# A change to a kernel

A Trainium2 kernel in Tile. Each change is traced through the code before it is run; then its result is given, and at the end why.

## The inputs

From the reference program:

~~~python
D_MODEL = 2048
BATCH = 1
SEQ = 128
DEPTH = 1
DEC_BATCH = 1
DEC_SEQ = 512
PAST_LEN = 256
GRID_W = 64
HEAD_DIM = 128
ATTN_WIDTH = D_MODEL // 2
NA_HEADS = ATTN_WIDTH // HEAD_DIM
POOL_WIDTH = D_MODEL - ATTN_WIDTH
POOL_GROUPS = 4
POOL_GROUP_WIDTH = POOL_WIDTH // POOL_GROUPS
POOL_WINDOWS = (2, 4, 8, 16)
MIX_WIDTH = ATTN_WIDTH + POOL_WIDTH
IN_WIDTH = 3 * ATTN_WIDTH + POOL_WIDTH
WIN_R_MAX = 8
WIN_C = 16
STRIP_C = 2 * WIN_C
Q_BLOCK = 128
D_FF = ((8 * D_MODEL + 3 * 256 - 1) // (3 * 256)) * 256
EPS = 1e-6
NEG = -1e30
kernel_name = "hybrid_natten_poolmix_flow_step"
_drawn_inputs = setup_inputs
def setup_inputs(seed: int = 0) -> dict:
    key = jax.random.key(seed)
    ks = jax.random.split(key, 24)
    f32 = jnp.float32
    def nrm(k, shape, scale):
        return jax.random.normal(k, shape, f32) * scale
    def gain(k, shape):
        return 1.0 + 0.05 * jax.random.normal(k, shape, f32)
    return {
        "x_prompt": nrm(ks[0], (BATCH, SEQ, D_MODEL), 1.0),
        "x_sample": nrm(ks[1], (DEC_BATCH, DEC_SEQ, D_MODEL), 1.0),
        "cache_k": nrm(ks[2], (DEC_BATCH, DEPTH, PAST_LEN, NA_HEADS, HEAD_DIM), 1.0),
        "cache_v": nrm(ks[3], (DEC_BATCH, DEPTH, PAST_LEN, NA_HEADS, HEAD_DIM), 1.0),
        "c": nrm(ks[4], (DEC_BATCH, D_MODEL), 1.0),
        "c_ctx": nrm(ks[5], (D_MODEL,), 1.0),
        "w_ada": nrm(ks[6], (DEPTH, D_MODEL, 6 * D_MODEL), 0.5 * D_MODEL ** -0.5),
        "b_ada": nrm(ks[7], (DEPTH, 6 * D_MODEL), 0.02),
        "norm1_g": gain(ks[8], (DEPTH, D_MODEL)),
        "w_in": nrm(ks[9], (DEPTH, D_MODEL, IN_WIDTH), D_MODEL ** -0.5),
        "q_norm_g": gain(ks[10], (DEPTH, HEAD_DIM)),
        "k_norm_g": gain(ks[11], (DEPTH, HEAD_DIM)),
        "rpb": nrm(ks[12], (DEPTH, NA_HEADS, 2 * WIN_R_MAX - 1, 2 * WIN_C - 1), 0.1),
        "w_pool": nrm(ks[13], (DEPTH, POOL_GROUPS, POOL_GROUP_WIDTH, POOL_GROUP_WIDTH), POOL_GROUP_WIDTH ** -0.5),
        "pool_scale": gain(ks[14], (DEPTH, POOL_WIDTH)),
        "out_norm_attn_g": gain(ks[15], (DEPTH, ATTN_WIDTH)),
        "out_norm_pool_g": gain(ks[16], (DEPTH, POOL_WIDTH)),
        "w_out": nrm(ks[17], (DEPTH, MIX_WIDTH, D_MODEL), MIX_WIDTH ** -0.5),
        "norm2_g": gain(ks[18], (DEPTH, D_MODEL)),
        "w_gate": nrm(ks[19], (DEPTH, D_MODEL, D_FF), D_MODEL ** -0.5),
        "w_up": nrm(ks[20], (DEPTH, D_MODEL, D_FF), D_MODEL ** -0.5),
        "w_down": nrm(ks[21], (DEPTH, D_FF, D_MODEL), D_FF ** -0.5),
    }
def setup_inputs(seed=0):
    import zlib
    import numpy as np
    out = dict(_drawn_inputs(seed))
    spreads = {}
    factors = {'q_norm_g': 7.568,
     'rpb': 7.637,
     'pool_scale': 5.6,
     'out_norm_attn_g': 5.533,
     'out_norm_pool_g': 5.673,
     'norm2_g': 4.224}
    for name, (base, spread) in spreads.items():
        noise = np.random.default_rng([zlib.crc32(name.encode()), seed]).standard_normal(out[name].shape)
        drawn = base * np.exp(spread * noise) if base else spread * noise
        out[name] = __import__('jax').numpy.asarray(drawn.astype(out[name].dtype))
    for name, factor in factors.items():
        out[name] = (out[name] * factor).astype(out[name].dtype)
    return out
~~~

## The kernel

This version passes the check below. Parts that the changes do not touch are left out, as marked.

~~~python
from contextlib import ExitStack
from types import SimpleNamespace
import concourse.bass as bass
import concourse.tile as tile
from concourse import mybir
from concourse.masks import make_identity
from concourse._compat import with_exitstack
F32 = mybir.dt.float32
F32R = mybir.dt.float32r
BF16 = mybir.dt.bfloat16
AF = mybir.ActivationFunctionType
ALU = mybir.AluOpType
AX = mybir.AxisListType
ENG = mybir.EngineType
PSUM = bass.MemoryType.PSUM
P = 128
D = 2048
NKT = D // P
NKP = NKT // 2
NT = 5
TOK = NT * P
HB = TOK // 2
HX = HB + 2
SMP = 512
HEADS = 8
DH = 128
AW = 1024
FF = 5632
NPAIR = FF // 256
# ... lines 30 to 35 left out
RPB_H = 15 * 31
RPB_PAD = 16
RW = 265
# ... lines 39 to 42 left out
def tile_hybrid_step(
# ... lines 44 to 52 left out
    w_ada: bass.AP,
# ... lines 54 to 61 left out
    y_prompt: bass.AP,
    y_sample: bass.AP,
    new_k: bass.AP,
    new_v: bass.AP,
):
# ... lines 67 to 71 left out
    def token_ap(sample, prompt, t, c0, cn):
        if t == NT - 1:
            return dram_ap(prompt, c0, [[D, P], [1, cn]])
        return dram_ap(sample, t * 16 * D + c0, [[D, 16], [GRID_W * D, ROWS], [1, cn]])
# ... lines 76 to 80 left out
    const = ctx.enter_context(tc.tile_pool(name="const", bufs=1))
    dram = ctx.enter_context(tc.tile_pool(name="dram", bufs=1, space=bass.MemoryType.DRAM))
    cp = ctx.enter_context(tc.tile_pool(name="cp", bufs=1, side="right", reuse_waits="tile"))
# ... lines 84 to 86 left out
    def c_tile(i):
        return cp.tile([P, 2 * HX], F32, tag=f"c{i}", name=f"c{i}", bufs=1)
    def quarters(tiles, w):
        return [t[:, h * w : h * w + w] for t in tiles for h in range(2)]
# ... lines 91 to 93 left out
    x2_s = dram.tile([NKT, P, TOK], F32, name="x2_s")
    c_s = dram.tile([P, NKT, 32], F32, name="c_s")
    x_s = dram.tile([NKT, P, TOK], F32, name="x_s")
    h2_s = dram.tile([NKT, P, TOK], F32, name="h2_s")
    yh_s = dram.tile([NPAIR, P, 7, HB], F32, name="yh_s")
    yl_s = dram.tile([NPAIR, P, 7, HB], F32, name="yl_s")
# ... lines 100 to 107 left out
    c4 = wp.tile([P, NKT, 32], F32, name="c4")
    nc.vector.memset(c4, 0.0)
    for s, v in ((0, V_C), (1, V_CC)):
        nc.scalar.activation(c4[:, :, s], vec[:, v : v + NKT], AF.Silu)
    nc.sync.dma_start(c_s, c4)
    gs = {1: const.tile([P, NKT, 2], F32, name="gs1"), 2: const.tile([P, NKT, 2], F32, name="gs2")}
    sh = {1: const.tile([P, NKT, 2], F32, name="sh1"), 2: const.tile([P, NKT, 2], F32, name="sh2")}
    gate_c = {2: const.tile([P, NKT, 2], F32, name="g1c"), 5: const.tile([P, NKT, 2], F32, name="g2c")}
    gk = const.tile([P, 2], F32, name="gk")
    nc.vector.tensor_scalar(gk[:, 0:1], vec[:, V_QG : V_QG + 1], DH**-0.5, None, op0=ALU.mult)
    nc.vector.tensor_tensor(gk[:, 1:2], gk[:, 0:1], vec[:, V_KG : V_KG + 1], op=ALU.mult)
    def rstd(out, ss, n, width):
        nc.vector.tensor_scalar(out, ss, 1.0 / width, EPS, op0=ALU.mult, op1=ALU.add)
        nc.gpsimd.tensor_tensor(out, out, nhalf[:, :n], op=ALU.pow)
    def load_k(w, k0, nk, c0, cn, raw):
        nc.sync.dma_start(
            raw.rearrange("p (k n) -> p k n", k=nk),
            w[k0 * P : (k0 + nk) * P, c0 : c0 + cn].rearrange("(k p) n -> p k n", p=P),
        )
        return raw
    def split(raw):
        hi = wp.tile([P, 512], F32R, tag="whi", name="whi", bufs=4)
        lo = wp.tile([P, 512], F32R, tag="wlo", name="wlo", bufs=4)
        nc.scalar.copy(hi, raw)
        nc.gpsimd.tensor_tensor(lo, raw, hi.bitcast(F32), op=ALU.subtract)
        return hi, lo
    def mm3(out, xhi, xlo, whi, wlo, first, last):
        mm(out, lhsT=xhi, rhs=whi, start=first, stop=False)
        mm(out, lhsT=xhi, rhs=wlo, start=False, stop=False)
        mm(out, lhsT=xlo, rhs=whi, start=False, stop=last)
    def finish_mod(which, k0, n, scale, shift, sh_vec, sc_vec):
        v_n = V_N1 if which == 1 else V_N2
        if scale is not None:
            bsc = vec[:, V_BADA + sc_vec * NKT + k0 :][:, :n].unsqueeze(2).broadcast_to([P, n, 2])
            gain = vec[:, v_n + k0 :][:, :n].unsqueeze(2).broadcast_to([P, n, 2])
            dst = gs[which][:, k0 : k0 + n, :]
            nc.vector.tensor_tensor(dst, scale, bsc, op=ALU.add)
            nc.vector.scalar_tensor_tensor(dst, dst, 1.0, gain, op0=ALU.add, op1=ALU.mult)
        if shift is not None:
            bsh = vec[:, V_BADA + sh_vec * NKT + k0 :][:, :n].unsqueeze(2).broadcast_to([P, n, 2])
            nc.vector.tensor_tensor(sh[which][:, k0 : k0 + n, :], shift, bsh, op=ALU.add)
    h_hi = [hp.tile([P, TOK], F32R, name=f"hhi{k}") for k in range(NKT)]
    h_lo = [hp.tile([P, TOK], F32R, name=f"hlo{k}") for k in range(NKT)]
    sp_cm, sp = pool("start")
    pp_cm, pp = pool("start_ps", space=PSUM)
    vacc = [[vc.tile([P, 512], F32, name=f"v{t}{vb}") for vb in range(2)] for t in range(NT)]
# ... lines 154 to 162 stand in the diff
                    w_ada[k * P : (k + nk) * P, c0 : c0 + m].rearrange("(k p) n -> p k n", p=P),
                )
            for kt in range(k, k + nk):
                j = kt % 4
                mm(
                    acc[32 * j : 32 * j + 32, 0 : 2 * m],
                    lhsT=c4[:, kt, :],
                    rhs=raw[:, kt - k, :],
                    start=kt < 4,
                    stop=kt >= NKT - 4,
                    tile_position=(0, 32 * j),
                )
            yield
        au = c_tile(2 + flip)
        nc.scalar.copy(au[:, 0 : 2 * m], acc[:, 0 : 2 * m])
        yield
        tr = pp.tile([P, 512], F32, tag="ada", name="tr", bufs=2)
        for q in range(2 * n):
            nc.tensor.transpose(tr[:, q * P : (q + 1) * P], au[:, q * P : (q + 1) * P], ident)
        red = sp.tile([P, 4, 2], F32, tag="red", name="red", bufs=2)
        nc.vector.tensor_reduce(
            red[:, 0 : 2 * n, :],
            tr[:, 0 : 2 * m].rearrange("p (c j s) -> p c s j", c=2 * n, j=4)[:, :, 0:2, :],
            axis=AX.X,
            op=ALU.add,
        )
        finish_mod(1, k0, n, red[:, 0:n, :], red[:, n : 2 * n, :], 0, 1)
    def turn(kt):
        ps_s = pp.tile([P, 512], F32, tag="tp", name="ps_s")
        ps_p = pp.tile([P, P], F32, tag="tq", name="ps_p")
        for t in range(4):
            nc.tensor.transpose(ps_s[:, t * P : (t + 1) * P], xn[t][:, kt * P : (kt + 1) * P], ident)
        nc.tensor.transpose(ps_p, xn[4][:, kt * P : (kt + 1) * P], ident)
        h = c_tile(kt % 2)[:, 0:TOK]
        hi, lo = h_hi[kt], h_lo[kt]
        for src, s, sl in ((ps_s, 0, slice(0, SMP)), (ps_p, 1, slice(SMP, TOK))):
            g, b = gs[1][:, kt, s : s + 1], sh[1][:, kt, s : s + 1]
            nc.scalar.activation(hi[:, sl], src, AF.Identity, bias=b, scale=g)
            nc.vector.tensor_scalar(h[:, sl], src, g, b, op0=ALU.mult, op1=ALU.add)
        nc.gpsimd.tensor_tensor(lo, h, hi.bitcast(F32), op=ALU.subtract)
    starts = [(0, 1), (1, 1)] + [(k, 2) for k in range(2, NKT, 2)]
    done = [0]
    def ada_stream():
        for b, block in enumerate(starts):
            yield from ada_start(*block, b % 2)
            done[0] = b + 1
    stream = ada_stream()
    def ada_until(b):
        while done[0] < b:
            next(stream, None)
    xn = []
    for t in range(NT):
        xn.append(sp.tile([P, D], F32, name=f"x{t}"))
        nc.sync.dma_start(xn[t], token_ap(x_sample, x_prompt, t, 0, D))
    ada_until(1)
    ss1 = sp.tile([P, NT], F32, name="ss1")
    rs1 = sp.tile([P, NT], F32, name="rs1")
    for t, xt in enumerate(xn):
        junk = wp.tile([P, 1024], F32, tag="raw", name="junk", bufs=3).bitcast(BF16)
        nc.scalar.activation(junk, xt, AF.Square, accum_out=ss1[:, t : t + 1])
        rstd(rs1[:, t : t + 1], ss1[:, t : t + 1], 1, D)
        nc.vector.tensor_scalar(xt, xt, rs1[:, t : t + 1], None, op0=ALU.mult)
    def store_v(vb):
        col = slice(vb * 512, vb * 512 + 512)
        for t in range(NT):
            nc.sync.dma_start(v_s[t * P : (t + 1) * P, col], vacc[t][vb])
# ... lines 229 to 235 stand in the diff
    IN_BLOCKS = [(3 * AW + 256 * i, 2 * HEADS + 2 * i) for i in range(4)]
    for i in range(4):
        IN_BLOCKS += [(256 * i, 2 * i), (AW + 256 * i, HEADS + 2 * i)]
    OUT_K = (4, 5, 6, 7, 0, 1, 2, 3)
    steps = [pair_of(w_in, i, c0) for c0, _ in IN_BLOCKS for i in range(NKP)]
    steps += [pair_of(w_out, i, j * 256) for j in range(8) for i in OUT_K]
    steps += [pair_of(w, i, q * 256) for q in range(NPAIR) for w in (w_gate, w_up) for i in range(NKP)]
    steps += [pair_of(w_down, p, j * 256) for p0, p1 in GROUPS for j in range(8) for p in range(p0, p1)]
    raws, xs = {}, {}
    fetched, summed = set(), set()
    def places(f, a, b):
        v = f[:, a, :]
        part, inner = list(v.ap)
        stride = f[:, 1, :].offset - f[:, 0, :].offset
        return bass.AP(tensor=v.tensor, offset=v.offset, ap=[part, [(b - a) * stride, 2], inner])
    def fetch(s):
        if s < len(steps) and s not in fetched:
            fetched.add(s)
            raws[s] = f = gu.tile([P, 8, P], F32, tag="wf", name="wf", bufs=3)
            nc.sync.dma_start(f[:, 4:8, :].rearrange("p s n -> p (s n)").rearrange("p (k n) -> p k n", k=2), steps[s])
    def sums(s, eng=nc.gpsimd):
        if s < len(steps) and s not in summed:
            summed.add(s)
            f = raws[s]
            tt = lambda o, a, b, op: eng.tensor_tensor(o, a, b, op=op)
            tt(f[:, 0, :], f[:, 7, :], f[:, 5, :], ALU.add)
            tt(f[:, 1, :], f[:, 0, :], f[:, 6, :], ALU.subtract)
            tt(f[:, 2:4, :], places(f, 6, 4), places(f, 7, 1), ALU.subtract)
    def x_hi(s):
        if s in raws and s not in xs:
            hi = gu.tile([P, 7, P], F32R, tag="xhi", name="xhi", bufs=3)
            lo = gu.tile([P, 7, P], F32R, tag="xlo", name="xlo", bufs=3)
            nc.scalar.copy(hi, raws[s][:, 0:7, :])
            xs[s] = hi, lo
    def x_lo(s, eng=nc.vector):
        if s in raws:
            f, (hi, lo) = raws.pop(s), xs[s]
            eng.tensor_tensor(lo, f[:, 0:7, :], hi.bitcast(F32), op=ALU.subtract)
# ... lines 274 to 279 left out
    def y_sum(y, i, eng):
        if y[0] is None:
            s_next[0] += 1
            y[0] = sum_pools[s_next[0] % len(sum_pools)].tile(list(y[1].shape), F32, tag="S", name="S", bufs=1)
        s, g = y
        tt = lambda o, a, b: eng.tensor_tensor(o, a, b, op=ALU.subtract)
# ... lines 286 to 291 left out
    def split_given(y, op, hi=True, lo=True, eng=nc.vector):
        _, g = y
        if hi:
            nc.scalar.copy(op[0][:, 4:7, :], g[:, 0:3, :])
        if lo:
            eng.tensor_tensor(op[1][:, 4:7, :], g[:, 0:3, :], op[0][:, 4:7, :].bitcast(F32), op=ALU.subtract)
    def split_sums(y, op, hi=True, lo=True, eng=nc.vector, part=slice(0, 4)):
        s, _ = y
        if hi:
            nc.scalar.copy(op[0][:, 0:4, :], s)
        if lo:
            eng.tensor_tensor(op[1][:, part, :], s[:, part, :], op[0][:, part, :].bitcast(F32), op=ALU.subtract)
# ... lines 304 to 306 left out
    def at(s, fn, *args):
        jobs.setdefault(s, []).append((fn, args))
    now = [0]
    def banks(w, n=7):
        return [psum.tile([P, HX], F32, tag="p", name="pp", bufs=7)[:, 0:w] for _ in range(n)]
    def products(ps, x, y, first, last, order):
        for n in order:
            b, (i, j) = ps[n], PRODUCTS[n]
            mm(b, lhsT=x[0][:, i, :], rhs=y[j][0], start=first, stop=False)
            mm(b, lhsT=x[0][:, i, :], rhs=y[j][1], start=False, stop=False)
            mm(b, lhsT=x[1][:, i, :], rhs=y[j][0], start=False, stop=last)
    def combine(ps, c):
        p1, p6, p5, p7, p3, p4, p2 = ps
        add = lambda o, a, b: nc.vector.tensor_tensor(o, a, b, op=ALU.add)
        nc.scalar.copy(c[0], p1)
        add(c[3], c[0], p6)
        add(c[1], c[3], p5)
        add(c[2], c[3], p7)
        add(c[3], c[2], p5)
        add(c[1], c[1], p3)
        add(c[2], c[2], p4)
        add(c[0], c[0], p2)
    def step(ps, y, first, out, order=range(7)):
        s = now[0]
        now[0] = s + 1
# ... lines 332 to 335 left out
        for fn, args in jobs.pop((s, 0), ()):
            fn(*args)
        products(ps, xs.pop(s), y, first, out is not None, order)
# ... lines 339 to 341 left out
        for fn, args in jobs.pop((s, 1), ()):
# ... lines 343 to 346 left out
    plan, makers, held = [], {}, {}
    E = {"DVE": nc.vector, "Pool": nc.gpsimd}
# ... lines 349 to 352 left out
    def op(eng, dur, key, fn, after=(), uses=(), lat=0.0):
# ... lines 354 to 362 left out
    def issue(begin=None, window=0.25):
# ... lines 364 to 366 left out
        while plan:
            ready = []
            for o in plan:
# ... lines 370 to 381 left out
                _, t, eng = min(
# ... lines 383 to 386 left out
            first = min(r[0] for r in ready)
            t, o, wanted, eng, dur = min((r for r in ready if r[0] <= first + window), key=lambda r: r[1].key)
# ... lines 389 to 400 left out
    def dma(key, kb, pairs, after=(), uses=()):
# ... lines 402 to 406 left out
    def on(names, key, n, fn, after=(), uses=(), copy=False):
# ... lines 408 to 412 left out
    def copy_to(e, out, src, scale=None):
# ... lines 414 to 457 left out
    def take(key, g, s, after=()):
        got = op("none", 0.0, key, lambda: None, (*taken, *after), (g,))
        taken[:] = [op("none", 0.0, key, lambda: None, (got,), (s,))]
        return got
# ... lines 462 to 468 left out
    def plan_split(key, y, g, s, w, get, given, summed):
        hi_g = on("ACT", key, 3 * w, lambda e: split_given(y(), get(), lo=False), given, (g,))
        lo_g = on("DVE Pool", key, 3 * w, lambda e: split_given(y(), get(), hi=False, eng=E[e]), (hi_g,), (g,))
        hi_s = on("ACT", key, 4 * w, lambda e: split_sums(y(), get(), lo=False), summed, (s, g))
        out = [lo_g]
        for part in (slice(0, 2), slice(2, 4)):
            out.append(
                on(
# ... lines 477 to 479 left out
                    lambda e, part=part: split_sums(y(), get(), hi=False, eng=E[e], part=part),
# ... lines 481 to 486 left out
    def plan_h(i, key):
        g, s = place("f"), place("f")
        y = lambda: (four(s, HB), four(g, HB))
        def join(e, j):
            d = g.tile[:, 2 * j * HB : 2 * j * HB + TOK]
            kt = 2 * i + j
            E[e].tensor_tensor(d, h_hi[kt].bitcast(F32), h_lo[kt].bitcast(F32), op=ALU.add)
        got = take(key, g, s)
        joined = [on("DVE Pool", key, TOK, lambda e, j=j: join(e, j), (got,), (g,)) for j in range(2)]
        summed = plan_y_sums(key, y, g, s, HB, joined)
        def hi(e):
            t_tiles[i] = [tl.tile([P, 3, HB], F32R, name=f"t{n}{i}") for n in ("hi", "lo")]
            nc.scalar.copy(h_hi[2 * i + 1][:, HB:TOK], four(s, HB)[:, 0, :])
            nc.scalar.copy(t_tiles[i][0], four(s, HB)[:, 1:4, :])
        def lo(e, part):
            if part == 0:
# ... lines 503 to 506 left out
        his = on("ACT", key, 4 * HB, hi, summed, (s,))
        return [
            on("DVE Pool", key, n, lambda e, part=part: lo(e, part), (his,), (s,)) for part, n in ((0, HB), (1, 3 * HB))
        ]
    def h_operand(i):
        out = []
        for h, t in zip((h_hi, h_lo), t_tiles[i]):
            even, odd = h[2 * i], h[2 * i + 1]
            out.append([odd[:, HB:TOK], t[:, 0, :], t[:, 1, :], t[:, 2, :], even[:, 0:HB], even[:, HB:TOK], odd[:, 0:HB]])
        return list(zip(*out))
    turn(0)
    for b, (k0, n) in enumerate(starts):
        more = b + 1 < len(starts)
        if not more:
            close(sp_cm)
            gu = ctx.enter_context(tc.tile_pool(name="gu", bufs=1, side="right", reuse_waits="tile"))
# ... lines 523 to 526 left out
        for vb in range(2):
            raw = load_k(w_in, k0, n, 2 * AW + vb * 512, 512, wp.tile([P, 1024], F32, tag="raw", name="raw", bufs=3)[:, 0 : n * 512])
            ws = [split(raw[:, i * 512 : i * 512 + 512]) for i in range(n)]
            for t in range(NT):
# ... lines 531 to 537 left out
                else:
                    nc.vector.tensor_tensor(dst, ps, dst, op=ALU.add)
                if b:
                    next(stream, None)
# ... lines 542 to 553 left out
    ps_cm, psum = pool("in_ps", space=PSUM)
    def ada_end(v, n, tr, red):
        nc.vector.tensor_reduce(
            red, tr.rearrange("p (c j s) -> p c s j", c=4, j=4)[:, :, 0:2, :], axis=AX.X, op=ALU.add
        )
        if v == 4:
            finish_mod(2, 4 * n, 4, red, None, 3, 4)
        elif v == 3:
            finish_mod(2, 4 * n, 4, None, red, 3, 4)
# ... lines 563 to 609 stand in the diff
    def drain(gen):
        for _ in gen:
            pass
    ADA = [(2, n) for n in range(4)] + [(4, n) for n in range(4)] + [(3, n) for n in range(4)]
    ADA_IN = 8
    def store_in(c, tile0):
        for i in range(2):
            nc.sync.dma_start(p_s[tile0 + i], c[i][:, 0:TOK])
    kind("f", 4, lambda i: fp.tile([P, 4 * HB], F32, tag=f"f{i}", name=f"f{i}", bufs=1))
    ready = [plan_h(i, 2.83 * i - 8) for i in range(NKP)]
    fetch(3)
    plan_first()
    group = plan_steps(NKP, 0.0, HB, h_operand, lambda i: ready[i], EARLY_FIRST)
    issue(window=0.1)
    for b, (_, tile0) in enumerate(IN_BLOCKS):
        c = [c_tile(2 * (b % 2) + n) for n in range(2)]
        if b == 0:
# ... lines 627 to 639 stand in the diff
            drain(ada)
            close(ad_cm)
            f_cm, fpl = pool("fa", side="right")
            early_cm, early = pool("early", side="right")
    close(tl_cm)
    close(hp_cm)
    close(ps_cm)
    hopA = ctx.enter_context(tc.tile_pool(name="hopA", bufs=1, reuse_waits="tile"))
    ssa = hopA.tile([P, NT, HEADS], F32, name="ssa")
    small = hopA.tile([P, 64], F32, name="small")
    def slot_tile(i, part, dtype):
        hop = hopA if i < 4 else hopB
        return hop.tile([P, 7 * HX], dtype, tag=f"{part}{i}", name=f"y{part}{i}", bufs=1)
    def slot(i, w):
        return [slot_tile(i, n, F32R)[:, 0 : 7 * w].rearrange("p (s n) -> p s n", s=7) for n in ("hi", "lo")]
    att_cm, att = pool("att")
    ps_cm, psum = pool("att_ps", space=PSUM)
    LEAD = 10.0
    att_kinds = set()
    def sb_kind(name, shape, n):
        att_kinds.add(name)
        kind(name, n, lambda i: att.tile(shape, F32, tag=f"{name}{i}", name=f"{name}{i}", bufs=1), LEAD)
    for name, shape, n in (
# ... lines 663 to 675 left out
        ("at", [P, NT, DH], 2),
# ... lines 677 to 679 left out
        ("red", [P, 4, 2], 2),
    ):
        sb_kind(name, shape, n)
    kind("f", 3, lambda i: fpl.tile([P, 4 * HX], F32, tag=f"f{i}", name=f"f{i}", bufs=1))
    for name in ("q", "k"):
        held[name][0] = 0.0
        makers[name] = lambda i, name=name: (att if i else early).tile(
            [P, TOK], F32, tag=f"{name}{i}", name=f"{name}{i}", bufs=1
        )
    for name, n in (("s", 2), ("tp", 2), ("o", 1), ("x", 3), ("y", 0)):
        att_kinds.add(name)
        kind(name, n, lambda i, name=name: psum.tile([P, 512], F32, tag=f"{name}{i}", name=name, bufs=1), LEAD)
    cmask = att.tile([P, 4, 256], F32, name="cmask")
    kgb = att.tile([P, DH], F32, name="kgb")
    def act(key, n, fn, after=(), uses=()):
        return on("ACT", key, n, lambda e: fn(), after, uses)
    def dve(key, n, fn, after=(), uses=()):
        return on("DVE", key, n, lambda e: fn(), after, uses)
    def affine(out, ss, width):
        nc.vector.tensor_scalar(out, ss, 1.0 / width, EPS, op0=ALU.mult, op1=ALU.add)
    def power(out, n):
        nc.gpsimd.tensor_tensor(out, out, nhalf[:, :n], op=ALU.pow)
    def rows_of(cols, diag, eng=nc.vector):
        eng.tensor_tensor(
# ... lines 704 to 706 left out
            op=ALU.mult,
# ... lines 708 to 712 left out
    UNIT = 3.4
# ... lines 714 to 719 left out
    def plan_head(h):
        hc = slice(h * DH, (h + 1) * DH)
        key = UNIT * (NT * h - 4)
        b = SimpleNamespace(**{n: place(n) for n in ("q", "k", "ck", "rt", "v", "ckT", "diag", "kn", "kp", "at", "aT", "r")})
        early = key - UNIT * 6
        k_in = dma(early, 330, lambda: [(b.k.tile, p_s[HEADS + h])], (), (b.k,))
        q_in = dma(early, 330, lambda: [(b.q.tile, p_s[h])], (), (b.q,))
        first = RPB_PAD + h * RPB_H + 7 * 31 + 15 - 16 + RW - 1
        rt_in = dma(
            early, 136, lambda: [(b.rt.tile, dram_ap(rpb, rpb.shape[0] - 1 - first, [[1, 16], [31, 8], [1, RW]]))], (), (b.rt,)
        )
        ck_in = dma(early, 131, lambda: [(b.ck.tile, cache_k[:, hc].rearrange("(c p) d -> p c d", p=P))], (), (b.ck,))
# ... lines 732 to 744 left out
        for n, (src, src_in) in enumerate(((b.k, k_in), (b.q, q_in))):
# ... lines 746 to 768 left out
        for c0, c1 in CUTS:
# ... lines 770 to 816 left out
        for t in range(NT):
# ... lines 818 to 823 left out
            if t < 4:
                def bias(e, t=t, bm=bm):
# ... lines 826 to 863 left out
            ex = act(
                key,
                n + 180,
                lambda s=s, pr=pr, st=st, n=n, rq=rq: nc.scalar.activation(
# ... lines 868 to 870 left out
                    bias=st.tile[:, 0:1],
                    scale=rq(),
# ... lines 873 to 920 left out
        for c0, c1 in CUTS:
# ... lines 922 to 939 left out
    zt = [slot_tile(3, "hi", F32), slot_tile(3, "lo", F32), slot_tile(2, "hi", F32)]
    z = [zt[e // 3][:, e % 3 * TOK : (e % 3 + 1) * TOK] for e in range(8)]
    sqs = zt[2][:, 2 * TOK : 3 * TOK]
    sqz = slot_tile(2, "lo", F32)
    work = [[slot_tile(i, n, F32) for n in ("hi", "lo")] for i in range(2)]
    kind("wk", 2, lambda i: work[i], LEAD)
    SH = EXT + EXP
    def plan_features(e, key):
# ... lines 948 to 953 left out
        loaded = dma(
# ... lines 955 to 973 left out
        def edges(name):
            eng = E[name]
# ... lines 976 to 983 left out
        for m in range(1, g + 2):
            halo = sum(2 ** (l - 2) for l in range(m + 1, g + 2))
            back, fore = (1, 0) if m == 1 else (2 ** (m - 2), 2 ** (m - 2))
            for c0, cn, unit, base, o0 in ((8, GRID_W, ROWS, 0, 0), (8, P, 1, EXT, SMP)):
                lo, hi = base + (c0 - halo) * unit, base + (c0 + cn + halo) * unit
# ... lines 989 to 998 left out
    def plan_pooling(key, step):
        added = None
        z_done, all_mm = {}, []
        for g in range(4):
# ... lines 1003 to 1005 left out
            for et in range(2):
                e = 2 * g + et
                scale = vec[:, V_PS + e : V_PS + e + 1]
# ... lines 1009 to 1056 left out
    def plan_row(key, ss_of, out_cols, diag, bank, after, uses, n=AW):
# ... lines 1058 to 1062 left out
        for c0, c1 in CUTS:
# ... lines 1064 to 1080 left out
    def once(make):
        got = []
# ... lines 1083 to 1087 left out
    def plan_operands(key, added, z_done, all_mm):
# ... lines 1089 to 1094 left out
        def scale(i, j, f):
# ... lines 1096 to 1099 left out
        scaled, pairs = {}, []
        for i in range(4):
            g, s = place("f"), place("f")
            y = lambda g=g, s=s: (four(s, HB), four(g, HB))
            got = take(key + i, g, s, rows)
# ... lines 1105 to 1120 left out
    def plan_attention_row(key):
        ss = small[:, 32 : 32 + NT]
        total = dve(key, 60, lambda: nc.vector.tensor_reduce(ss, ssa, axis=AX.X, op=ALU.add), added_up)
        diag = once(lambda: c_tile(0)[:, 0:TOK])
        return plan_row(key, lambda: ss, r_att, diag, "x", (total,), ())
    def plan_attention_operands(key, switch, hold, rows):
        out = []
        for i in range(4):
# ... lines 1129 to 1131 left out
            got = take(k - 8, g, s, added_up[-1:])
            loaded = dma(
# ... lines 1134 to 1136 left out
                (got, *a_stored[2 * i : 2 * i + 2]),
                (g,),
            )
            def scale(e, j, g=g):
                d = g.tile[:, 2 * j * HB : 2 * j * HB + TOK]
                E[e].tensor_tensor(d, d, hold.row, op=ALU.mult)
            scaled = [on("DVE Pool", k, TOK, lambda e, j=j, f=scale: f(e, j), (loaded, *rows), (g,)) for j in range(2)]
# ... lines 1144 to 1150 left out
    kind("xi", 1, lambda i: c_tile(1)[:, 0:512])
    kind("xo", 1, lambda i: c_tile(3)[:, 0:512], LEAD + 9)
    def plan_x(t, n, key, bank="x", after=()):
        xi, xo, x = place("xi"), place("xo"), place(bank)
        loaded = dma(key - 6, 262, lambda: [(xi.tile, token_ap(x_sample, x_prompt, t, n * 512, 512))], after, (xi,))
# ... lines 1156 to 1158 left out
        turned = op("PE", 4 * TURN, key, turn_x, (loaded,), (xi, x))
# ... lines 1160 to 1179 left out
    def one_bank(n=512):
        return psum.tile([P, 512], F32, tag="x", name="x", bufs=1)[:, 0:n]
    def to_output():
        nonlocal hopB, psum
# ... lines 1184 to 1187 left out
        ff_cm, psum = pool("ff_ps", space=PSUM)
# ... lines 1189 to 1192 left out
    kind("b", 1, lambda i: one_bank())
# ... lines 1194 to 1200 left out
    c = [c_tile(q) for q in range(2)]
    combine(group.ps, quarters(c, HB))
# ... lines 1203 to 1209 left out
    def x2_add(j, c, q):
        kt = 2 * j + q
        for s, sl in ((0, slice(0, SMP)), (1, slice(SMP, TOK))):
            nc.vector.scalar_tensor_tensor(
                c[q][:, sl], c[q][:, sl], gate_c[2][:, kt, s : s + 1], xo.xT[:, q, sl], op0=ALU.mult, op1=ALU.add
            )
    def x2_block(j, c):
        for q in range(2):
            x2_add(j, c, q)
            nc.sync.dma_start(x2_s[2 * j + q], c[q][:, 0:TOK])
        for q in range(2):
            if j == 0 and q == 0:
                xo.sumsq = c_tile(2)[:, 0:TOK]
                nc.scalar.activation(xo.sumsq, c[q][:, 0:TOK], AF.Square)
            else:
                nc.scalar.activation(xo.xT[:, q, :], c[q][:, 0:TOK], AF.Square)
                nc.gpsimd.tensor_tensor(xo.sumsq, xo.sumsq, xo.xT[:, q, :], op=ALU.add)
    def h2_block(j, c):
        for q in range(2):
            kt = 2 * j + q
            for s, sl in ((0, slice(0, SMP)), (1, slice(SMP, TOK))):
                nc.scalar.activation(c[q][:, sl], c[q][:, sl], AF.Copy, scale=gs[2][:, kt, s : s + 1])
            nc.sync.dma_start(h2_s[kt], c[q][:, 0:TOK])
    x_load(0)
# ... lines 1234 to 1240 stand in the diff
            c = [c_tile(q) for q in range(2)] if n == NKP - 1 else None
            step(ps, both(yslot[n]), n == 0, c and quarters(c, HB))
            if j == 1 and n == 2:
                x2_block(0, cs0)
            if j == 1 and n == 4:
# ... lines 1246 to 1252 stand in the diff
    drain(ada)
    for fn, args in jobs.pop((now[0], 0)):
        fn(*args)
    r_col = small[:, 15:20]
    h2_op = {}
    def plan_h2(i, key, stored, clear):
        g, s = place("f"), place("f")
        y = lambda: (four(s, HX), four(g, HX))
        from_x2 = i >= 6
        def load():
            out = []
            for j in range(2):
                src = (x2_s if from_x2 else h2_s)[2 * i + j].rearrange("p (h n) -> p h n", h=2)
                out.append((four(g, HX)[:, 2 * j : 2 * j + 2, 0:HB], src))
            return out
        def scale(e, j):
            kt = 2 * i + j
            for h, c0, c1, s in ((0, 0, HB, 0), (1, 0, SMP - HB, 0), (1, SMP - HB, HB, 1)):
                part = four(g, HX)[:, 2 * j + h, c0:c1]
                copy_to(e, part, part, gs[2][:, kt, s : s + 1])
        def shift(e):
            cols = sh[2][:, 2 * i : 2 * i + 2, :].rearrange("p k s -> p (k s)")
            copy_to(e, four(g, HX)[:, :, HB:HX], cols.unsqueeze(2).broadcast_to([P, 4, 2]))
        got = take(key - 6, g, s)
        loaded = dma(key - 6, 660, load, (got, *stored), (g,))
        scaled = [loaded, on("ACT DVE", key - 6, 20, shift, (got,), (g,), True)]
        if from_x2:
            scaled += [on("ACT DVE", key, TOK + 400, lambda e, j=j: scale(e, j), (loaded,), (g,), True) for j in range(2)]
        summed = plan_y_sums(key, y, g, s, HX, scaled)
        def get():
            if i not in h2_op:
                h2_op[i] = slot(i, HX)
            return h2_op[i]
        return plan_split(key, y, g, s, HX, get, (*scaled, clear), (*summed, clear))
    kind("f", 3, lambda i: fpl.tile([P, 4 * HX], F32, tag=f"f{i}", name=f"f{i}", bufs=1))
    kind("b", 1, lambda i: one_bank())
# ... lines 1289 to 1292 left out
    def combine7():
        hold7.c = [c_tile(q) for q in range(2)]
        combine(last_w.ps, quarters(hold7.c, HB))
    comb = op("DVE", 2.9, T_BLK, combine7, (last_w.ops[-1],))
    stored, squared = [], []
    for q in range(2):
        added = dve(T_BLK, TOK, lambda q=q: x2_add(7, hold7.c, q), (comb, x_got))
        stored.append(dma(T_BLK, 330, lambda q=q: [(x2_s[14 + q], hold7.c[q][:, 0:TOK])], (added,)))
        sq = on("ACT Pool", T_BLK, TOK, lambda e, q=q: square(e, xo.xT[:, q, :], hold7.c[q][:, 0:TOK]), (added,))
        squared.append(
            on(
# ... lines 1304 to 1306 left out
                lambda e, q=q: E[e].tensor_tensor(xo.sumsq, xo.sumsq, xo.xT[:, q, :], op=ALU.add),
# ... lines 1308 to 1313 left out
    h2_first, rows_used[:] = None, []
    hold_rho, rho_done = plan_row(
        T_BLK + 8, lambda: st()[:, :, 0], r_col, lambda: xo.xT[:, 0, :], "b", (norm_sums,), (b0,), D
    )
    h2_ready = []
    for i in range(NKP):
        h2_ready.append(plan_h2(i, T_BLK + 2.83 * i - 16, stored if i == 7 else (), last_w.ops[i]))
    WEIGHT.update(DVE=0.7, ACT=0.3)
# ... lines 1322 to 1333 stand in the diff
            return [(0, HB, cols[q])]
        return [(0, SMP - HB, cols[q - 1]), (SMP - HB, HB, cols[q])]
    def scale_rho(t):
        for tile_ in t:
            v = tile_.rearrange("p (h n) -> p h n", h=2)[:, :, 0:HB]
            nc.vector.tensor_tensor(v, v, xo.rho.rearrange("p (h n) -> p h n", h=2), op=ALU.mult)
    def gate(t, part):
        for q, cq in list(enumerate(quarters(t, HX)))[2 * part : 2 * part + 2]:
            for c0, c1, b in halves(t, q):
                nc.scalar.activation(cq[:, c0:c1], cq[:, c0:c1], AF.Silu, bias=b)
    def pair_view(t):
        return t.rearrange("p (h n) -> p h n", h=2)[:, :, 0:HB]
    def f_sums(sg, c):
        g = [q[:, 0:HB] for q in quarters(c, HX)]
        t = [q[:, 0:HB] for q in quarters(sg, HX)]
# ... lines 1349 to 1351 left out
        sub(t[2], g[1], g[3])
        sub(t[3], g[0], t[1])
    def f_split(pair, first, blocks):
        yh = rhop.tile([P, 4, HB], F32R, tag="yh", name="yh", bufs=1)
        n = 0
        for v in blocks:
            w = v.shape[1]
            hi = yh[:, n : n + w, :]
# ... lines 1360 to 1371 stand in the diff
        f_split(pair, 4, [pair_view(c[0]), pair_view(c[1])[:, 0:1, :]])
    ready, loading = {}, {}
    def y_load(p, part):
        if part == 0:
            loading[p] = slot(p % YB, HB)
            ready[p] = both(loading[p])
        to, src = loading[p][part // 2], (yh_s, yl_s)[part // 2]
        c0, c1 = ((0, 4), (4, 7))[part % 2]
# ... lines 1380 to 1388 stand in the diff
            if pair == 0 and up == 1:
                close(xt_cm)
                close(f_cm)
                rho_cm, rhop = pool("rho")
                rho = rhop.tile([P, TOK], F32, name="rho")
# ... lines 1394 to 1400 stand in the diff
                c = [c_tile(q) for q in range(2)]
                combine(first_ff.ps, quarters(c, HX))
            else:
                ps = banks(HX)
                for n in range(NKP):
# ... lines 1406 to 1418 stand in the diff
                at((now[0], 1), gate, sg, 0)
                at((now[0] + 1, 1), gate, sg, 1)
        if pair == NPAIR - 2:
            drain(ada_gen)
            ada_gen = None
    acc = []
# ... lines 1425 to 1449 stand in the diff
        else:
            tr = psum.tile([P, HX], F32, tag="p", name="ytr", bufs=7)[:, 0 : 256 * len(js)]
        for q in range(2 * len(js)):
            src = acc[2 * js[q // 2] + q % 2][:, t * P : (t + 1) * P]
            nc.tensor.transpose(tr[:, q * P : (q + 1) * P], src, ident)
        return tr
    rooms = [0]
# ... lines 1457 to 1468 stand in the diff
            tr = turn_y((j,), t, "p", 7)
            if t % 2:
                nc.scalar.copy(r3[:, t, :], tr)
            else:
                nc.vector.tensor_copy(r3[:, t, :], tr)
            nc.sync.dma_start(token_ap(y_sample, y_prompt, t, j * 256, 256), r3[:, t, :])
    for gi, (p0, p1) in enumerate(GROUPS):
        n = p1 - p0
        base = now[0]
        last_group = gi == len(GROUPS) - 1
# ... lines 1479 to 1516 stand in the diff
def _constants():
    import numpy as np
    order = np.array([r * GRID_W + c for c in range(GRID_W) for r in range(ROWS)])
    mask = np.full((P, 4, 256), -1e30, np.float32)
    for cb in range(4):
        cols = np.repeat(np.arange(32) + KEY_COL[cb], ROWS)
        for jj in range(16):
            st = min(max(cb * 16 + jj - WIN_C // 2, 0), GRID_W - WIN_C)
# ... lines 1525 to 1529 left out
    for g, w in enumerate(POOL_WINDOWS):
# ... lines 1531 to 1533 left out
def kernel(**inputs):
# ... lines 1535 to 1545 left out
    given = [
        ("x_prompt", i["x_prompt"].reshape(P, D)),
        ("x_sample", i["x_sample"].reshape(SMP, D)),
# ... lines 1549 to 1553 left out
        ("w_ada", i["w_ada"][0]),
# ... lines 1555 to 1565 left out
    for name, a in given:
        a = np.ascontiguousarray(a)
        arrays[f"in_{name}_dram"] = a
        args.append(nc.dram_tensor(f"in_{name}_dram", a.shape, mybir.dt.from_np(a.dtype), kind="ExternalInput").ap())
    flat = [(P, D), (SMP, D), (P, AW), (P, AW)]
    for k, (shape, dtype) in enumerate(_OUTS):
        args.append(nc.dram_tensor(f"out_{k}_dram", flat[k], mybir.dt.from_np(np.dtype(dtype)), kind="ExternalOutput").ap())
# ... lines 1573 to 1575 left out
    return tuple(r.results[0][f"out_{k}_dram"].reshape(shape) for k, (shape, _) in enumerate(_OUTS))
~~~

## The check

Each version is built for the chip and then run in the instruction-level simulator with its race detector on. The run must end, and the outputs must be finite and agree with the reference within bounds. A version can fail by a data race, a semaphore race, a deadlock, NaN or inf, wrong values, a read of memory that it has not written, or a refusal by the build. The simulator fills memory that was never written with NaN and refuses most reads of bytes that still belong to an earlier tile. Tile gives a tile its slot at its first write; tiles of one tag take their slots in the order in which the code first writes them, while other ready work may be reordered; a deadlock over slots is found when the kernel is built. The race detector takes semaphore waits and drains, with what follows from them, as order. Queue order serves between TensorE's matmuls and transposes, except in the row-tile case below; on another engine it does not order a compute instruction's write after an earlier compute instruction's read, whatever the distance. It also counts as data races, when nothing orders them, two engines on one PSUM bank and 32-partition quadrant, reads included; two matmuls from different row tiles of one tiling mode into one bank and quadrant; and two Pool instructions in which different Q7 cores both read or both write the same 16 partitions, the cores being counted from each operand's start partition. A wait on an engine's compute instruction covers its earlier compute instructions. Most reads of SBUF or PSUM bytes last written under another tensor's name are refused, padding included.

## Change 1, to the kernel above

~~~diff
--- before.py
+++ after.py
@@ -154,9 +154,10 @@
     def ada_start(k0, n, flip):
         m = n * P
         acc = pp.tile([P, 512], F32, tag="ada", name="acc", bufs=2)
-        nk = 4 // n
+        nk = 4
         for k in range(0, NKT, nk):
-            raw = sp.tile([P, nk, 2 * m], F32, tag="araw", name="araw", bufs=5)
+            raw = sp.tile([P, 8 * 2 * P], F32, tag="araw", name="araw", bufs=3)[:, 0 : nk * 2 * m]
+            raw = raw.rearrange("p (k n) -> p k n", k=nk)
             for half, c0 in ((0, D + k0 * P), (1, k0 * P)):
                 nc.sync.dma_start(
                     raw[:, :, half * m : half * m + m],
@@ -229,7 +230,7 @@
         nc.sync.dma_start(new_v[:, col], vacc[4][vb])
     PRODUCTS = ((6, 6), (1, 1), (0, 0), (2, 2), (3, 5), (5, 3), (4, 4))
     EARLY_FIRST = (0, 4, 6, 1, 2, 3, 5)
-    GROUPS = ((0, 4), (4, 8), (8, 13), (13, 18), (18, 22))
+    GROUPS = ((0, 3), (3, 7), (7, 12), (12, 17), (17, 22))
     YB = 7
     def pair_of(w, i, c0):
         return w[2 * i * P : (2 * i + 2) * P, c0 : c0 + 256].rearrange("(k p) n -> p k n", p=P)
@@ -563,47 +564,57 @@
         else:
             bias = vec[:, V_BADA + v * NKT + 4 * n :][:, :4].unsqueeze(2).broadcast_to([P, 4, 2])
             nc.vector.tensor_tensor(gate_c[v][:, 4 * n : 4 * n + 4, :], red, bias, op=ALU.add)
-    def ada_stream2(units, apool, nk, bank, shared=None, bufs=4):
-        flat = [(u, k) for u in range(len(units)) for k in range(0, NKT, nk)]
+    def ada_stream2(units, rooms, nset, rest, bank, red_pool, red_bufs):
+        flat = [(u, k) for u in range(len(units)) for k in range(0, NKT, 4)]
         loaded = {}
         def load(a):
             if a < len(flat):
                 (v, n), k = units[flat[a][0]], flat[a][1]
-                raw = shared(a % bufs)[:, 0 : nk * 512] if shared else apool.tile([P, nk * 512], F32, tag="araw", name="araw", bufs=bufs)
-                loaded[a] = load_k(w_ada, k, nk, v * D + n * 512, 512, raw)
-        rest = shared(bufs) if shared else apool.tile([P, 1024], F32, name="rest")
+                loaded[a] = got = rooms(a % nset)
+                c0 = v * D + n * 512
+                if isinstance(got, list):
+                    for i, r in enumerate(got):
+                        nc.sync.dma_start(r, w_ada[(k + i) * P : (k + i + 1) * P, c0 : c0 + 512])
+                else:
+                    load_k(w_ada, k, 4, c0, 512, got)
+                    loaded[a] = [got[:, i * 512 : i * 512 + 512] for i in range(4)]
         c4 = rest[:, 0:512].rearrange("p (k s) -> p k s", k=NKT)
         sb = rest[:, 512:1024]
         nc.sync.dma_start(c4, c_s)
-        for a in range(bufs - 1):
+        for a in range(nset):
             load(a)
-        yield
+        yield False
         for a, (u, k) in enumerate(flat):
             v, n = units[u]
             if k == 0:
                 acc = bank()
-            load(a + bufs - 1)
             raw = loaded.pop(a)
-            for i in range(nk):
-                kt = k + i
-                j = kt % 4
+            for i in range(4):
                 mm(
-                    acc[32 * j : 32 * j + 32, :],
-                    lhsT=c4[:, kt, :],
-                    rhs=raw[:, i * 512 : i * 512 + 512],
-                    start=kt < 4,
-                    stop=kt >= NKT - 4,
-                    tile_position=(0, 32 * j),
+                    acc[32 * i : 32 * i + 32, :],
+                    lhsT=c4[:, k + i, :],
+                    rhs=raw[i],
+                    start=k == 0,
+                    stop=k == NKT - 4,
+                    tile_position=(0, 32 * i),
                 )
-            if k == NKT - nk:
+            load(a + nset)
+            if k == NKT - 4:
                 nc.scalar.copy(sb, acc)
-                yield
+                yield True
                 tr = bank()
                 for q in range(4):
                     nc.tensor.transpose(tr[:, q * P : (q + 1) * P], sb[:, q * P : (q + 1) * P], ident)
-                red = hopA.tile([P, 4, 2], F32, tag="red2", name="red2", bufs=1) if shared else apool.tile([P, 4, 2], F32, tag="red2", name="red2", bufs=2)
+                red = red_pool.tile([P, 4, 2], F32, tag="red2", name="red2", bufs=red_bufs)
                 ada_end(v, n, tr, red)
-            yield
+            yield False
+    def ada_pool(units, apool, nset, bank):
+        rooms = lambda i: apool.tile([P, 2048], F32, tag="araw", name="araw", bufs=nset)
+        return ada_stream2(units, rooms, nset, apool.tile([P, 1024], F32, name="rest"), bank, apool, 2)
+    def run_at(gen, due):
+        if due or asked[0]:
+            asked[0] = next(gen, None)
+    asked = [False]
     def run(gen, n=1):
         for _ in range(n):
             next(gen, None)
@@ -627,13 +638,13 @@
             combine(group.ps, quarters(c, HB))
             close(fp_cm)
             ad_cm, ad = pool("ada", side="right")
-            ada = ada_stream2(ADA[:ADA_IN], ad, 2, lambda: psum.tile([P, 512], F32, tag="x", name="x", bufs=1))
+            ada = ada_pool(ADA[:ADA_IN], ad, 2, lambda: psum.tile([P, 512], F32, tag="x", name="x", bufs=1))
         else:
             ps = banks(HB)
             for i in range(NKP):
                 step(ps, h_operand(i), i == 0, quarters(c, HB) if i == NKP - 1 else None)
                 if b > 1 or i > 2:
-                    run(ada)
+                    run_at(ada, i % 2 == 0)
         if b < len(IN_BLOCKS) - 1:
             at((now[0], 0), store_in, c, tile0)
         if b == len(IN_BLOCKS) - 2:
@@ -1234,7 +1245,8 @@
     fa_tile = lambda i: fpl.tile([P, 4 * HX], F32, tag=f"f{i}", name=f"f{i}", bufs=1)
     fa = [fa_tile(i) for i in range(3)]
     ada_rooms = [fa[i][:, h * 512 : h * 512 + 512] for i in range(2) for h in range(2)] + fa[2:]
-    ada = ada_stream2(ADA[8:], None, 1, one_bank, lambda i: ada_rooms[i], 4)
+    ada = ada_stream2(ADA[8:], lambda i: ada_rooms[0:4], 1, ada_rooms[4], one_bank, hopA, 1)
+    run(ada)
     for j in range(1, 7):
         ps = banks(HB)
         for n in range(NKP):
@@ -1246,7 +1258,7 @@
                 h2_block(0, cs0)
             if n == 3:
                 x_load(j)
-            run(ada, 1 + n % 2)
+            run_at(ada, n % 2 == 0)
         at((now[0], 0), x2_block, j, c)
         if j < 6:
             at((now[0] + 2, 0), h2_block, j, c)
@@ -1322,12 +1334,13 @@
     first_ff = plan_steps(NKP, T_BLK, HX, lambda i: both(h2_op[i]), lambda i: h2_ready[i], EARLY_FIRST, (comb,))
     issue(window=0.1)
     xo.rho = hold_rho.row
+    def add_shift(t):
+        for q, cq in enumerate(quarters(t, HX)):
+            for c0, c1, b in halves(t, q):
+                nc.scalar.activation(cq[:, c0:c1], cq[:, c0:c1], AF.Identity, bias=b)
     def times(t, sg):
-        for q, (cq, bq) in enumerate(zip(quarters(t, HX), quarters(sg, HX))):
-            for c0, c1, b in halves(t, q):
-                nc.vector.scalar_tensor_tensor(
-                    cq[:, c0:c1], cq[:, c0:c1], b, bq[:, c0:c1], op0=ALU.add, op1=ALU.mult
-                )
+        for a, b in zip(t, sg):
+            nc.vector.tensor_tensor(pair_view(a), pair_view(a), pair_view(b), op=ALU.mult)
     def halves(t, q):
         cols = [c[:, HB : HB + 1] for c in quarters(t, HX)]
         if q % 2 == 0:
@@ -1360,12 +1373,14 @@
             nc.scalar.copy(hi, v)
             nc.vector.tensor_tensor(v, v, hi.bitcast(F32), op=ALU.subtract)
             n += w
-        nc.sync.dma_start(yh_s[pair][:, first : first + n, :], yh[:, 0:n, :].bitcast(F32))
-        n = first
-        for v in blocks:
-            w = v.shape[1]
-            nc.sync.dma_start(yl_s[pair][:, n : n + w, :], v)
-            n += w
+        def store():
+            nc.sync.dma_start(yh_s[pair][:, first : first + n, :], yh[:, 0:n, :].bitcast(F32))
+            m = first
+            for v in blocks:
+                w = v.shape[1]
+                nc.sync.dma_start(yl_s[pair][:, m : m + w, :], v)
+                m += w
+        at((now[0], 1), store)
     def split_f_sums(sg, pair):
         f_split(pair, 0, [pair_view(t) for t in sg])
     def split_f_given(c, pair):
@@ -1380,9 +1395,10 @@
         nc.sync.dma_start(to[:, c0:c1, :].bitcast(F32), src[p][:, c0:c1, :])
     f0 = now[0] - NKP
     last_up = f0 + 8 * (2 * NPAIR - 1)
-    for p in range(GROUPS[0][1]):
-        for part in range(4):
-            at((last_up + p, 1), y_load, p, part)
+    def late_loads(first, pairs):
+        for i, (p, part) in enumerate((p, part) for p in pairs for part in range(4)):
+            at((first + 1 + 2 * i // 3, 1), y_load, p, part)
+    late_loads(last_up, range(GROUPS[0][1]))
     ada_gen = None
     for pair in range(NPAIR):
         for up in range(2):
@@ -1394,7 +1410,7 @@
                 nc.scalar.copy(rho, xo.rho)
                 xo.rho = rho
                 ad_cm, ad = pool("ada3", side="right")
-                ada_gen = ada_stream2([(5, n) for n in range(4)], ad, 1, one_bank)
+                ada_gen = ada_pool([(5, n) for n in range(4)], ad, 1, one_bank)
             if pair == NPAIR - 1 and up == 0:
                 close(ad_cm)
             if pair + up == 0:
@@ -1406,13 +1422,14 @@
                     c = [c_tile(2 * up + q) for q in range(2)] if n == NKP - 1 else None
                     step(ps, both(h2_op[n]), n == 0, c and quarters(c, HX))
                     if ada_gen is not None:
-                        run(ada_gen)
+                        run_at(ada_gen, n % 4 == 0)
             if up:
                 at((now[0], 0), scale_rho, c)
+                at((now[0], 1), add_shift, c)
                 at((now[0] + 1, 0), times, c, sg)
                 at((now[0] + 2, 0), f_sums, sg, c)
                 at((now[0] + 3, 0), split_f_sums, sg, pair)
-                at((now[0] + 5, 0), split_f_given, c, pair)
+                at((now[0] + 6, 0), split_f_given, c, pair)
             else:
                 sg = c
                 at((now[0], 0), scale_rho, sg)
@@ -1425,25 +1442,17 @@
     for n in ("hi", "lo"):
         y = slot_tile(7, n, F32)
         acc += [y[:, q * TOK : (q + 1) * TOK] for q in range(3)]
-    def accumulate(gi, j, c):
+    def start_sum(j):
+        for kt in (2 * j, 2 * j + 1):
+            nc.sync.dma_start(acc[kt], x2_s[kt])
+    def accumulate(j, c):
         for q in range(2):
             kt = 2 * j + q
             for s, sl in ((0, slice(0, SMP)), (1, slice(SMP, TOK))):
-                g = gate_c[5][:, kt, s : s + 1]
                 a = acc[kt][:, sl]
-                if gi == 0:
-                    nc.scalar.activation(a, a, AF.Copy, scale=g)
-                else:
-                    nc.vector.scalar_tensor_tensor(a, c[q][:, sl], g, a, op0=ALU.mult, op1=ALU.add)
-    x2_in = {}
-    def load_x2(j):
-        x2_in[j] = t = slot_tile(1, ("hi", "lo")[j % 2], F32)[:, 0 : 2 * TOK].rearrange("p (k n) -> p k n", k=2)
-        for q in range(2):
-            nc.sync.dma_start(t[:, q, :], x2_s[2 * j + q])
-    def add_x2(j):
-        t = x2_in.pop(j)
-        for q, eng in ((0, nc.vector), (1, nc.gpsimd if j < 7 else nc.vector)):
-            eng.tensor_tensor(acc[2 * j + q], acc[2 * j + q], t[:, q, :], op=ALU.add)
+                nc.vector.scalar_tensor_tensor(
+                    a, c[q][:, sl], gate_c[5][:, kt, s : s + 1], a, op0=ALU.mult, op1=ALU.add
+                )
     def turn_y(js, t, tag, bufs):
         if tag == "x":
             tr = one_bank(256 * len(js))
@@ -1457,12 +1466,13 @@
     def room():
         rooms[0] += 1
         i = rooms[0] % 4
-        return slot_tile(2 + i // 2, ("hi", "lo")[i % 2], F32)[:, 0 : 4 * HB]
+        free = [n for n in range(YB) if n not in [p % YB for p in range(*GROUPS[-1])]]
+        return slot_tile(free[i // 2], ("hi", "lo")[i % 2], F32)[:, 0 : 4 * HB]
     def finish(j, t):
         tr = turn_y((j, j + 1), t, "x", 1)
         yt = room()[:, 0:512]
         nc.scalar.copy(yt, tr)
-        nc.sync.dma_start(token_ap(y_sample, y_prompt, t, j * 256, 512), yt)
+        nc.scalar.dma_start(token_ap(y_sample, y_prompt, t, j * 256, 512), yt)
     def finish_end(j):
         r3 = room().rearrange("p (t n) -> p t n", t=NT)
         for t in range(NT):
@@ -1479,38 +1489,43 @@
         if not last_group:
             q0, q1 = GROUPS[gi + 1]
             early = YB - n
-            for q in range(q1 - q0):
+            for q in range(min(early, q1 - q0)):
                 for part in range(4):
-                    s = base + 1 + 2 * (4 * q + part) if q < early else base + 7 * n + q - early
-                    at((s, 1), y_load, q0 + q, part)
+                    at((base + 1 + 2 * (4 * q + part) * n // 5, 1), y_load, q0 + q, part)
+            late_loads(base + 7 * n, range(q0 + early, q1))
         for j in range(8):
-            if gi == 0 and j == 2:
+            if gi == 0 and j == 3:
                 close(rho_cm)
                 dn_cm, dn = pool("dn")
                 for i in range(8):
                     acc.append(dn.tile([P, TOK], F32, name=f"acc{i}"))
-            if gi == 0 and j == 5:
-                acc += [c_tile(i)[:, 0:TOK] for i in range(2)]
-            if last_group:
-                load_x2(j)
+                for i in (3, 4):
+                    at((now[0], 1), start_sum, i)
+            if gi == 0 and j == 0:
+                for i in (0, 1):
+                    at((now[0], 1), start_sum, i)
+            if gi == 0 and j == 1:
+                at((now[0] + 1, 1), start_sum, 2)
+            if gi == 0 and j > 3:
+                if j == 5:
+                    acc += [c_tile(i)[:, 0:TOK] for i in range(2)]
+                if j + 1 < 8:
+                    at((now[0], 1), start_sum, j + 1)
             spare = [one_bank(HB)] if (gi * 8 + j) % 2 and not last_group else []
             ps = spare + banks(HB, 7 - len(spare))
             for p in range(p0, p1):
                 if p == p1 - 1:
-                    c = acc[2 * j : 2 * j + 2] if gi == 0 else [c_tile(2 + q)[:, 0:TOK] for q in range(2)]
+                    c = acc[4:6] if gi + j == 0 else [c_tile(2 + q)[:, 0:TOK] for q in range(2)]
                     step(ps, ready[p], p == p0, quarters(c, HB))
                 else:
                     step(ps, ready[p], p == p0, None)
             if not last_group or j < 7:
-                at((now[0], 0), accumulate, gi, j, c)
-                if last_group:
-                    at((now[0], 0), add_x2, j)
+                at((now[0], 0), accumulate, j, c)
             if last_group and j % 2 and j < 7:
                 for t in range(NT):
-                    at((now[0] + 1 + t, 1), finish, j - 1, t)
+                    at((now[0] + 2 + t, 1), finish, j - 1, t)
     finish_end(6)
-    accumulate(gi, 7, c)
-    add_x2(7)
+    accumulate(7, c)
     finish_end(7)
     close(dn_cm)
 _OUTS = [((1, 128, 2048), "float32"), ((1, 512, 2048), "float32"), ((1, 1, 128, 8, 128), "float32"), ((1, 1, 128, 8, 128), "float32")]
~~~

### Trace

1. Hunks in order.
 - `ada_start`: `nk = 4`; tag `araw` becomes a [P, 2048] F32 tile, `bufs=3`.
 - `GROUPS` becomes 3, 4, 5, 5, 5 pairs.
 - `ada_stream2`: loads by `rooms`, four k-tiles per chunk, the load behind the matmuls; `ada_pool`, `run_at` and `asked` are new.
 - Input blocks and output blocks: `run_at(ada, ...)`; fa rooms with a set of one, plus `run(ada)`.
 - `add_shift` on ACT; `times` becomes a `tensor_tensor`.
 - `f_split`: the stores become a job; `split_f_given` moves from +5 to +6.
 - `late_loads`: new timing for `y_load`.
 - `start_sum` loads x2 straight into `acc`; `load_x2` and `add_x2` go; c tiles 2 and 3 serve group 0 from j=1; `room` picks the free slots; `finish` stores from the ACT queue.

2. `ada_start`. For n=1, m=128 and the slice is 4·256=1024 wide; for n=2, m=256 and it is 4·512=2048, exactly 8·2·128. The view `(k n)` gives n=2m, and `raw[:, kt - k, :]` has 2m columns, matching `acc[..., 0 : 2*m]`. Both halves are DMA-written before the matmul reads them. j = 0..3 lands on quadrants 0, 32, 64, 96: column tiles, not row tiles. Fewer yields per block are harmless, since `next(stream, None)` tolerates exhaustion.

3. Space there: 3·8192=24576 B against 5·4096=20480 B, growth 4096 B. Printed tiles: h 81920, vacc 20480, c tiles 10304, whi/wlo 16384, raw 12288, c4 2048, x 40960, araw 24576, together 208960 B. `gs`, `sh`, `gate_c` add 768, giving 209728; the small `red`, `ss1`, `rs1` and `gk` add about 112. Against about 208 KiB = 212992 B, some 3.1 KB is left for `vec`, `ident`, `nhalf` and anything in lines left out. By the vector names, `vec` is near 190 columns (760 B), and an fp32 identity takes 512 B. The printed part fits; the exact total stands in omitted lines.

4. `ada_stream2` with `ada_pool`, nset=2. Chunks 0 and 1 load first, then chunk 0 is multiplied, then `load(2)` takes a tile of two-slot tag `araw`; its first write needs only chunk 0's matmuls, already written above it. Room is 2·8192+4096 against the earlier 4·4096+4096, equal; `ada3` has 8192+4096, equal to 4·2048+4096. `start=k == 0` marks the first matmul in each quadrant: the Trainium skill says the zero region is bank × written quadrants, so four starts on four quadrants do not clear one another.

5. Could one-buffer tag `x` lock up, with `acc` open across steps? `acc` is read by `nc.scalar.copy(sb, acc)`, then `yield True` sets `asked[0]`, and the next step creates `tr`. Any other tile of tag `x` waits for that copy, whose data come only from weights and c4. The queue over the slot is acyclic.

6. fa rooms. `ada_rooms[0:4]` are four 512-wide pieces of fa[0] and fa[1] (1024 of 1288), and `ada_rooms[4]` is fa[2], 1024 needed of 1288. The list branch DMAs each piece; with nset=1 `load(a + 1)` overwrites pieces whose matmuls precede it, an ordinary tracked write after read. `drain(ada)` comes before the later `kind("f", ...)` tiles, so the old tiles end there.

7. `add_shift` and `times`. `scale_rho` at (N,0) scales columns 0:HB; `add_shift` at (N,1) adds the bias from column HB, which nobody overwrites; `times` at N+1 multiplies. This equals (x·rho+b)·gate, and `gate` on sg ran at the end of the up=0 pass. Both operands of `times` are 3-D SBUF views of equal shape. Identity with a [P,1] bias is legal on ACT.

8. Deferred store. Inside step s, `now[0]` is s+1, so `at((now[0], 1), store)` runs at s+1, phase 1. Sums: split at N+3, stored at N+4; given: N+6 and N+7. `n` is final when the closure runs (4 or 3). The single `yh` buffer is written for given at N+6 after the N+4 store. c tiles 0 and 1 are next written at N+7, after the N+4 store; 2 and 3 at N+15 in a middle pair. `close(rho_cm)` at j=3 is at base+9, after base+7.

9. The last pair: N = base. Group 0 has three steps per j. j=0 ends at base+2 and uses `acc[4:6]`; j=1 ends at base+5 and calls `c_tile(2)`, whose old tile is still used by `split_f_given` at base+6 and its store at base+7. Is that a deadlock? The new tile's first write, `nc.scalar.copy(c[0], p1)`, waits for the release of the old tile, hence for the base+7 store. That store needs the ACT copy and DVE subtraction of `f_split`, which need f_sums results from base+2 and `yh`, freed by the base+4 store. None needs PSUM, j=1's combine or a later matmul. These are ready work and may pass the blocked combine; j=2's products stall for banks meanwhile. No cycle closes, and the old data is held until its last accessor. It costs time, not correctness, though it depends on that reordering.

10. `start_sum`. `accumulate(j)` reads x2 in acc[2j], acc[2j+1]. j=0,1 load at (base,1) into acc[0..3]; accumulate(0) is at base+3. acc[4:6] is the scratch product of j=0, read at (base+3,0); `start_sum(2)` is at (base+4,1), after it, and accumulate(2) at base+9. At j=3 eight tiles are appended, so 3 and 4 (acc[6..9]) exist; j=4 loads 5 (acc[10], acc[11]), j=5 loads 6, j=6 loads 7 in c tiles 0 and 1, appended at j=5. accumulate(7) is at base+24. Every read has its write, and x2_s was stored before, tracked through DRAM.

11. `y_load`. Offsets 2·i//3 for 12 parts are 0,0,1,2,2,3,4,4,5,6,6,7: pair 0 starts last_up+1 after h2_op[0]'s last read at last_up; pair 2 starts +6 and ends at base, used at base+2. Group 1→2: early=3 fills slots 0,1,2; late pair 10 (slot 3) at base+29 after p=3's read at base+28; pair 11 at base+31, finished base+33, used at the next group's step 4 (base+36). Group 2→3: pair 16 (slot 2) ends at base'+3, used at base'+4. Group 3→4 has the same spacing.

12. Output end. The last group holds slots 3,4,5,6,0, so `free` is [1, 2]; p=15 and 16 left them in group 3. `finish` for j=5 runs at base+32..36, all within 40 steps, after accumulate at base+30. The ACT queue store is an ordinary HWDGE DMA.

13. Weighing: nothing printed gives a race, an unwritten read or a wrong value. The riskiest access is c tile 2 reused at base+5 before the old tile's uses at base+6 and +7; it is closed because those uses depend only on finished work and may be scheduled first. The remaining risk is that slot order or the start-phase space, partly in omitted lines. The forecast is a pass.

Verdict before the run: it passes the check (chance of passing: 66 in 100).

### Result

The version deadlocked.

~~~text
DeadlockException: Deadlock detected!
Tile c2_22197 (needed by I-22225, InstTensorCopy from kernel.py::322) is waiting for a slot of tag 'c2' (without tag= or offset=, a tile's tag is its name) of pool 'cp' (bufs=1); all of that tag's slots are held by c2_21942.
Tile pp_22241 (needed by I-22268, InstMatmult from kernel.py::316) is waiting for a slot of tag 'p' of pool 'ff_ps' (bufs=7); all of that tag's slots are held by pp_22115, pp_22116, pp_22117, pp_22118, pp_22119, pp_22120, pp_22240.
Tile wf_22247 (needed by I-22248, InstDMACopy from kernel.py::256) is waiting for a slot of tag 'wf' (without tag= or offset=, a tile's tag is its name) of pool 'gu' (bufs=3); all of that tag's slots are held by wf_22121, wf_22161, wf_22199.
If the tiles on a line above must be live at the same time, raise bufs= for their tag or give some of them another tag.
  line 1588, in kernel: with tile.TileContext(nc) as tc:
~~~

## Trying a fix

Step 9 names the fault: c2_22197, for j=1 of group 0, needs the slot of c2_21942, read later by split_f_given; its assumed bypass did not happen, so pp_22241 and wf_22247 stall too. Scratch for j=1 must avoid c2 and c3: acc[4:6] serves, with start_sum(2) after accumulate(1).

~~~diff
--- before.py
+++ after.py
@@ -1505,6 +1505,6 @@
                 for i in (0, 1):
                     at((now[0], 1), start_sum, i)
-            if gi == 0 and j == 1:
-                at((now[0] + 1, 1), start_sum, 2)
+            if gi == 0 and j == 2:
+                at((now[0], 1), start_sum, 2)
             if gi == 0 and j > 3:
                 if j == 5:
@@ -1516,5 +1516,5 @@
             for p in range(p0, p1):
                 if p == p1 - 1:
-                    c = acc[4:6] if gi + j == 0 else [c_tile(2 + q)[:, 0:TOK] for q in range(2)]
+                    c = acc[4:6] if gi == 0 and j < 2 else [c_tile(2 + q)[:, 0:TOK] for q in range(2)]
                     step(ps, ready[p], p == p0, quarters(c, HB))
                 else:
~~~

The first new c2 and c3 writes move to base+8, behind the store at base+7. The scratch is read at (base+3,0) and (base+6,0), rewritten at base+5 between them, and loaded with x2 at (base+6,1) before accumulate(2) at base+9. No space is added. A later slot cycle or a value error hidden by the build refusal remains possible, but the printed order favours a pass. Chance of passing: 82 in 100.

The patched version passed the check.

The run confirms that moving j=1's scratch cures the fault for the check; the patched version was not run on a chip. The cause's "must avoid c2 and c3" is too strong: finishing `split_f_given` and its store ahead of the base+5 combine would also order the uses. The patch keeps the 3, 4, 5, 5, 5 groups but issues `start_sum(2)` at base+6, not base+4, so that load has less lead. Neither hunk was tested alone.

## Why change 1 failed

The deciding rule is that a new tile waits while the old one holds its tag's only slot, and the old one is released only after its last access. The message shows that rule at work. It does not name what kept the old tile's remaining accessors from running; the code shows two candidates. The `nc.scalar.copy` of `split_f_given` stands behind the blocked combine's copy on the scalar engine, and the later `store` stands behind the stalled weight fetch on `nc.sync`.

The starting kernel was protected by `c = acc[2 * j : 2 * j + 2] if gi == 0`, which kept c tiles 2 and 3 out of group 0.

On a chip. The build stops while the instructions are being ordered, so no program exists and nothing reaches a chip.

The trace in hindsight. Step 9 reached the place: it counted base+5 against base+6 and base+7 and named the blocked combine. It then closed with "These are ready work and may pass the blocked combine" and "No cycle closes". That took it for granted that all the old tile's later accessors would be scheduled, without following the engines they share. Step 13 repeated the closure, calling the uses dependent "only on finished work".

The printed code shows the inversion plainly: the first write of a one-slot tag stands before the last access of its holder. The patched version puts them in the other order.

The counts that decide the case hold in steps 8 and 9, and so do step 11's loads. Step 10 is right for the failing version; in the patched version the scratch is also used for j=1. Step 7 places `gate` on `sg` at the end of the up=0 pass; its jobs, at `(now[0], 1)` and `(now[0] + 1, 1)`, run in the first two steps of the up=1 pass, still well before `times`, so nothing follows from the slip. Step 9 also says that `split_f_given` needs the f_sums results; it splits the products that `times` left in the c tiles, while the printed writes of `f_sums` go to `sg`. On the c tiles it has to wait only for the reads of `f_sums`, and that slip decides nothing either. The patched version passed, so no second fault stood behind the first for the check.

To carry over. When a change defers a tile's last use, or brings forward the first write of a later tile of its tag, compare the two in code order. With `bufs=1` the later tile is the next one; with more buffers it is the one that needs the old tile's slot. If the write comes first, do not take it for granted that reordering will undo it: follow what each remaining use of the old tile waits for, the engine and queue that it shares with the blocked work included.
